# A change to a kernel

A Trainium2 kernel in raw Bass. Each change is traced through the code before it is run; then its result is given, and at the end why.

## The inputs

From the reference program:

~~~python
D_MODEL = 1024
BATCH = 1
SEQ = 256
DEPTH = 1
DEC_BATCH = 1
DEC_SEQ = 2048
PAST_LEN = 128
MIX_POOL = D_MODEL // 4
MIX_LRU = D_MODEL // 2
MIX_CONV = D_MODEL // 4
MIX_WIDTH = MIX_POOL + MIX_LRU + MIX_CONV
IN_COLS = MIX_POOL + 2 * MIX_LRU + 2 * MIX_CONV
POOL_WINDOWS = (2, 4, 8, 16)
POOL_GROUPS = len(POOL_WINDOWS)
POOL_GROUP_WIDTH = MIX_POOL // POOL_GROUPS
LRU_HEADS = 8
LRU_HEAD_DIM = MIX_LRU // LRU_HEADS
LRU_CONV_WIDTH = 4
RG_C = 8.0
CONV_WIDTH = 31
CONV_GROUPS = 4
N_EXPERTS = 16
CAPACITY_FACTOR = 2
D_FF_EXPERT = 11 * D_MODEL // 8
RMS_EPS = 1e-6
GN_EPS = 1e-5
kernel_name = 'hybrid_pool_rglru_conformer_ec_encoder'
~~~

The reference program's inputs, by name, type and shape:

~~~text
x_prompt: float32 [1, 256, 1024]
x_sample: float32 [1, 2048, 1024]
norm1_g: float32 [1, 1024]
w_in: float32 [1, 1024, 1792]
pool_w: float32 [1, 4, 64, 64]
pool_scale: float32 [1, 256]
lru_conv_w: float32 [1, 4, 512]
lru_conv_b: float32 [1, 512]
lru_wa: float32 [1, 2, 8, 64, 64]
lru_ba: float32 [1, 2, 512]
lru_wx: float32 [1, 2, 8, 64, 64]
lru_bx: float32 [1, 2, 512]
lru_lambda: float32 [1, 2, 512]
conv_dw_w: float32 [1, 31, 256]
conv_dw_b: float32 [1, 256]
conv_gn_g: float32 [1, 256]
conv_gn_b: float32 [1, 256]
conv_pw_w: float32 [1, 256, 256]
conv_pw_b: float32 [1, 256]
w_out: float32 [1, 1024, 1024]
norm2_g: float32 [1, 1024]
router_w: float32 [1, 1024, 16]
exp_w_gate: float32 [1, 16, 1024, 1408]
exp_w_up: float32 [1, 16, 1024, 1408]
exp_w_down: float32 [1, 16, 1408, 1024]
final_g: float32 [1024]
~~~

## The kernel

This version passes the check below. Parts that the changes do not touch are left out, as marked.

~~~python
from contextlib import ExitStack
import concourse.bass as bass
from concourse import mybir
F32 = mybir.dt.float32
F32R = mybir.dt.float32r
BF16 = mybir.dt.bfloat16
I32 = mybir.dt.int32
ALU = mybir.AluOpType
ACT = mybir.ActivationFunctionType
AX = mybir.AxisListType
P = 128
D = 1024
KD = D // P
SAMPLE, PROMPT = 2048, 256
T = SAMPLE + PROMPT
NT = T // P
ST = SAMPLE // P
PTL = PROMPT // P
E = 16
FF = 11 * D // 8
KF = FF // P
CAP_S = 2 * SAMPLE // E
CAP_P = 2 * PROMPT // E
SLOTS = CAP_S + CAP_P
NLRU = 4
RMS_EPS = 1e-6
GN_EPS = 1e-5
PAD = 16
ROW = PAD + SAMPLE + PAD + PROMPT + PAD
LO, HI = PAD, ROW - PAD
SEQ = [(PAD, SAMPLE), (PAD + SAMPLE + PAD, PROMPT)]
SEG = [(512 * s, PAD + 512 * s, 512) for s in range(SAMPLE // 512)] + [(SAMPLE, SEQ[1][0], PROMPT)]
NS = len(SEG)
# ... lines 34 to 45 left out
V_LRU = V_PSC + 2
L_CW, L_CB, L_BA, L_BX, L_LAM, L_N = 0, 4, 5, 7, 9, 11
# ... lines 48 to 54 left out
def wait(eng, sem, value):
    if isinstance(value, int) and value <= 0:
        return
    eng.wait_ge(sem, value)
def apart(eng, passed):
    eng.sem_inc(passed, 1)
class Steps:
    def __init__(self, eng, sem):
        self.eng, self.sem, self.base, self.n = eng, sem, 0, 0
    def done(self, ins):
        ins.then_inc(self.sem, 1)
        self.n += 1
    def wait(self):
        self.eng.wait_ge(self.sem, self.base + self.n)
    def link(self, ins):
        self.done(ins)
        self.wait()
    def enter(self, i, per):
        self.start = self.base + self.n
        self.base, self.n, self.per = self.start + i * per, 0, per
    def leave(self, count):
        assert self.n == self.per, (self.n, self.per)
        self.base, self.n = self.start + count * self.per, 0
def encoder_layer(nc, x, consts, vecs, norm1_g, w_in, pool_w, lru_wa, lru_wx, conv_pw_w, w_out,
                  norm2_g, router_w, w_gate, w_up, w_down, final_g, y):
    ctx = ExitStack()
    with ctx:
        sem_of = lambda name: ctx.enter_context(nc.semaphore(name))
        base = -(-nc.sbuf_base // 64) * 64
        limit = nc.sbuf_usable_end
        class Region:
            def __init__(self, at):
                self.at = at
            def take(self, name, shape, dt):
                size = 2 if dt == BF16 else 4
                for n in shape[1:]:
                    size *= n
                t = nc.alloc_sbuf_tensor_at(name, shape, dt, offset=self.at)
                self.at = -(-(self.at + size) // 32) * 32
                assert self.at <= limit, (name, self.at, limit)
                return t
# ... lines 96 to 106 left out
        sp = keep.take("sp", [P, 8, NLRU, 2], F32)
        vec_l = keep.take("vec_l", [P, L_N], F32)
        sp_l = keep.take("sp_l", [P, 2, 2], F32)
# ... lines 110 to 116 left out
        lower = Region(keep.at)
        normT = lower.take("normT", [P, KD, T], F32)
        w_ring_at = lower.at
        w_ring = lower.take("w_ring", [P, 2, KD, P], F32)
        bd_w = lower.take("bd_w", [P, 4, P], F32)
        bd_pool = lower.take("bd_pool", [P, 2, P], F32)
# ... lines 123 to 129 stand in the diff
        late = Region(limit - LATE)
        aff = late.take("aff", [P, NT, E], F32)
        slot_of = late.take("slot_of", [P, NT, E], F32)
        gate_parts = late.take("gate_parts", [P, NT, E, 3], BF16)
# ... lines 134 to 137 left out
        same_e = late.take("same_e", [P, P], F32R)
        found = late.take("found", [P, 2], F32R)
# ... lines 140 to 170 left out
        x_h = s5.take("x_h", [P, KD, SLOTS], F32R)
        x_l = s5.take("x_l", [P, KD, SLOTS], F32R)
        h_h = s5.take("h_h", [P, KF, SLOTS], F32R)
        h_l = s5.take("h_l", [P, KF, SLOTS], F32R)
        gathered = s5.take("gathered", [P, 3, D], F32)
# ... lines 176 to 185 left out
        ps = ctx.enter_context(nc.psum_tensor("ps", [P, 8, 512], F32))
# ... lines 187 to 192 left out
        passed = sem_of("passed")
# ... lines 194 to 197 left out
        act_step, dve_step, pool_step = sem_of("act_step"), sem_of("dve_step"), sem_of("pool_step")
        n1_xld = [sem_of(f"n1_xld{q}") for q in range(4)]
        n1_sd, n1_hr, n1_tr = sem_of("n1_sd"), sem_of("n1_hr"), sem_of("n1_tr")
        n1_eva, n1_evd = sem_of("n1_eva"), sem_of("n1_evd")
        sp_ready, sp_set, bf_set = sem_of("sp_ready"), sem_of("sp_set"), sem_of("bf_set")
        rows_zeroed = sem_of("rows_zeroed")
        w_ld = [sem_of(f"w_ld{p}") for p in range(2)]
        seg_full, seg_out = sem_of("seg_full"), sem_of("seg_out")
        glu = sem_of("glu")
        conv_done = sem_of("conv_done")
        mean_full, centred, gn_norm, gn_sil, gn_out = (sem_of(n) for n in
            ("mean_full", "centred", "gn_norm", "gn_sil", "gn_out"))
        squared, gn_aff = sem_of("squared"), sem_of("gn_aff")
# ... lines 211 to 218 stand in the diff
        wo_hi, wo_lo = sem_of("wo_hi"), sem_of("wo_lo")
        mi_ld = [sem_of(f"mi_ld{p}") for p in range(2)]
        s3x_ld = [sem_of(f"s3x_ld{p}") for p in range(2)]
# ... lines 222 to 228 left out
        th_ge, th_cnt, thr_ready, thr_wide = (sem_of(n) for n in ("th_ge", "th_cnt", "thr_ready", "thr_wide"))
# ... lines 230 to 235 left out
        x_got, x_tr, xh_done, xl_done = (sem_of(n) for n in ("x_got", "x_tr", "xh_done", "xl_done"))
# ... lines 237 to 240 left out
        (G_A0, G_G0, G_A1, G_G1, G_P0, G_P1, G_U, G_VAR0, G_GT, G_VAR1, G_PM0, G_PM1, G_PW0, G_PW1,
         G_LOOP) = range(15)
        PER_L = 6
        FIRST_W = [10, 12, 11, 13, 0, 1, 2, 6]
        FIRST_G = [G_A0, G_G0, G_A1, G_G1, G_P0, G_P1, G_U, G_GT]
        x_rows = lambda t: x[bass.ds(t * P, P), :]
        def wo_in(k):
# ... lines 248 to 253 stand in the diff
        YTR0 = 2
        YOUT0 = 2
        def over_tiles(e, body, step=None, per=0):
            for t in range(2):
                body(t, t, 0)
            with e.Fori(0, NT // 2 - 2) as i:
                if step:
                    step.enter(i, per)
                for p in range(2):
                    body(2 * i + 2 + p, p, i + 1)
                if step:
                    step.leave(NT // 2 - 2)
            for t in range(NT - 2, NT):
                body(t, t % 2, t // 2)
        def ring_tiles(e, body, step=None, per=0):
            for t in range(2):
                body(t, t, 0)
            with e.Fori(0, (NT - 2) // 4) as i:
# ... lines 272 to 275 left out
                if step:
                    step.leave((NT - 2) // 4)
        block = ctx.enter_context(nc.Block())
        @block.sync
        def _(sp_eng):
            e = sp_eng
# ... lines 282 to 301 stand in the diff
                        for g, src in ((0, lru_wa), (1, lru_wx)):
                            e.dma_start(bd_w[64 * h:64 * h + 64, 2 * d + g, 64 * h:64 * h + 64],
# ... lines 304 to 311 stand in the diff
                            pool_w[g, :, :]).then_inc(bdp_ld, 16)
            e.dma_start(pw_sb[:], conv_pw_w.rearrange("(k p) n -> p k n", p=P)).then_inc(bdp_ld, 16)
            bd_load(0)
            for n in range(2, 8):
                w_load(n, FIRST_W[n])
            def store_row(src, tile, s):
                for (c0, n), t0 in zip(SEQ, (0, SAMPLE)):
                    e.dma_start(mixed[bass.ds(tile * P, P), t0:t0 + n], rows[:, src, c0:c0 + n]
                                ).then_inc(mix_st[s], 16)
            e.wait_ge(seg_out, NS * (G_PM0 + 1))
            store_row(10, 0, 0)
            e.wait_ge(seg_out, NS * (G_PM1 + 1))
            store_row(11, 1, 1)
            e.wait_ge(seg_out, NS * (G_PW0 + 1))
            store_row(2, 6, 2)
            e.wait_ge(seg_out, NS * (G_PW1 + 1))
            store_row(4, 7, 3)
            with e.Fori(0, NLRU - 1) as l:
                for n, c in ((0, 3 + l), (1, 7 + l)):
                    e.wait_ge(seg_full, NS * (G_LOOP + PER_L * l - 1 + n))
                    apart(e, passed)
                    e.dma_start(w_ring[:, n, :, :], w_tile(c)).then_inc(w_ld[n], 16)
                e.wait_ge(seg_full, NS * (G_LOOP + PER_L * l + 4))
# ... lines 335 to 339 left out
            for k in range(KD):
                if k < 2:
                    e.wait_ge(seg_full, NS * (G_LOOP + PER_L * (NLRU - 2) + 5 + k))
# ... lines 343 to 353 left out
            def s3_load(t, p):
                wait(e, mi_lo, t - 1)
                apart(e, passed)
                e.dma_start(mix_in[:, p, :, :], mix_v[:, :, bass.ds(t * P, P)]).then_inc(mi_ld[p], 16)
                wait(e, s3_sd, t - 1)
                apart(e, passed)
                e.dma_start(s3_x[:, p, :], x_rows(t)).then_inc(s3x_ld[p], 16)
            def resid_store(t, p):
                e.wait_ge(resid_r, 2 * t + 2)
                apart(e, passed)
                e.dma_start(resid[bass.ds(t * P, P), :], s3_r[:, p, :]).then_inc(resid_st[p], 16)
            def tokens_store(t, p):
                e.wait_ge(s3_hr, t + 1)
                apart(e, passed)
                e.dma_start(tokens[bass.ds(t * P, P), :], s3_h[:, p, :]).then_inc(tok_st[p], 16)
            def chunk_src(ex, n):
                if n < 2 * KF:
                    w = (w_gate, w_up)[n % 2][bass.ds(ex, 1), :, (n // 2) * P:(n // 2 + 1) * P]
                    return w.rearrange("a (k p) n -> p (a k) n", p=P)
                w = w_down[bass.ds(ex, 1), :, (n - 2 * KF) * P:(n - 2 * KF + 1) * P]
                return w.rearrange("a (k p) n -> p (a k) n", p=P)
            def chunk_load(ex, n):
                k = KD if n < 2 * KF else KF
# ... lines 377 to 385 stand in the diff
            with e.Fori(0, NT // 2 - 1) as i:
                for p in range(2):
                    resid_store(2 * i + p, p)
                    s3_load(2 * i + p + 2, p)
# ... lines 390 to 404 left out
            def f_load(t, q):
                wait(e, f_y, t - 3)
                apart(e, passed)
                e.dma_start(fin_x[:, q, :], resid[bass.ds(t * P, P), :]).then_inc(fx_ld[q], 16)
            def f_store(t, p):
                e.wait_ge(f_y, t + 1)
                apart(e, passed)
                e.dma_start(y[bass.ds(t * P, P), :], fin_y[:, p, :]).then_inc(f_st[p], 16)
# ... lines 413 to 429 left out
        @block.gpsimd
        def _(pool):
            e = pool
# ... lines 433 to 447 stand in the diff
                    step.link(e.tensor_tensor(b[half, 2:ROW - 1], a[half, 1:ROW - 2],
                                              a[half, 3:ROW], ALU.add))
                else:
                    step.link(e.tensor_tensor(b[:, 2:ROW - 1], a[:, 1:ROW - 2], a[:, 3:ROW], ALU.add))
                    step.link(e.tensor_tensor(a[:, 4:ROW - 3], b[:, 2:ROW - 5], b[:, 6:ROW - 1], ALU.add))
                    step.link(e.tensor_tensor(b[half, 8:ROW - 7], a[half, 4:ROW - 11],
                                              a[half, 12:ROW - 3], ALU.add))
# ... lines 455 to 459 left out
                step.wait()
                step.link(e.tensor_scalar(a[:, LO:HI], a[:, LO:HI], cst[:, C_INVW + i:C_INVW + i + 1],
                                          None, ALU.mult))
                e.tensor_tensor(z[:, LO:HI], a[:, LO:HI], z[:, LO:HI], ALU.subtract).then_inc(pooled, 1)
                e.wait_ge(pooled, i + 1)
            e.wait_ge(gn_out, 2)
            e.wait_ge(seg_full, NS * (G_PW1 + 1))
            e.memset(rows[:, 0:6, PAD + SAMPLE:PAD + SAMPLE + PAD], 0.0).then_inc(rows_zeroed, 1)
            mid = slice(LO, HI)
            with e.Fori(0, NLRU) as l:
                e.wait_ge(ge_arg, l + 1)
                e.tensor_tensor(rows[:, 6, mid], rows[:, 6, mid], rows[:, 8, mid], ALU.mult).then_inc(ge_out, 1)
                for d in range(2):
                    e.wait_ge(seg_out, NS * (G_LOOP + PER_L * l + 2 * d + 2))
                    it = rows[:, 1 + 3 * d, mid]
                    e.tensor_tensor(it, it, rows[:, 9, mid], ALU.mult).then_inc(lru_i, 1)
                e.wait_ge(ge_sig, l + 1)
                e.tensor_tensor(rows[:, 8, mid], rows[:, 8, mid], rows[:, 6, mid], ALU.mult).then_inc(ge_out, 1)
            def gather(nx):
                e.wait_ge(list_ready, nx + 1)
                if not (isinstance(nx, int) and nx == 0):
                    e.wait_ge(x_tr, KD * nx)
# ... lines 482 to 487 left out
                e.wait_ge(x_got, 48 * nx + 48)
# ... lines 489 to 510 left out
        def _(act):
# ... lines 512 to 516 left out
            e.activation(sp[:, 1, :, :], sp[:, 0, :, :], ACT.Exp, scale=-1.0).then_inc(sp_ready, 1)
            def rms(x_ap, junk, which, q, ready):
                one = slice(q, q + 1)
                step.link(e.activation(junk, x_ap, ACT.Square, accum_out=ssq[:, which, one]))
                e.activation(sdev[:, which, one], ssq[:, which, one], ACT.Sqrt, bias=RMS_EPS,
                             scale=1.0 / D).then_inc(ready, 1)
            def n1_evac(t, p):
# ... lines 524 to 530 stand in the diff
                e.wait_ge(n1_xld[q], 16 * k + 16)
                rms(n1_x[:, q, :], n1_sq[:], 0, q, n1_sd)
                if not (isinstance(t, int) and t == 0):
                    n1_evac(t - 1, 1 - p)
            ring_tiles(e, n1_tile, step, 4)
            n1_evac(NT - 1, 1)
            def evac(g, row, func, between=(), **kw):
                for s, (t0, c0, n) in enumerate(SEG):
                    e.wait_ge(seg_full, NS * g + s + 1)
                    e.activation(rows[:, row, c0:c0 + n], ps[:, s, 0:n], func, **kw).then_inc(seg_out, 1)
# ... lines 541 to 544 left out
            def gn_square(i):
                for s, (t0, c0, n) in enumerate(SEG):
                    e.wait_ge(centred, NS * i + s + 1)
                    e.activation(rows[:, V[i], c0:c0 + n], rows[:, C[i], c0:c0 + n],
                                 ACT.Square).then_inc(squared, 1)
            def gn_scale(i):
                evac((G_VAR0, G_VAR1)[i], V[i], ACT.Ln, bias=GN_EPS)
                e.wait_ge(seg_out, NS * ((G_VAR0, G_VAR1)[i] + 1))
                e.activation(rows[:, V[i], LO:HI], rows[:, V[i], LO:HI], ACT.Exp, scale=-0.5
                             ).then_inc(gn_norm, 1)
            def gn_affine(i):
                g, b = vec[:, V_GNG + i:V_GNG + i + 1], vec[:, V_GNB + i:V_GNB + i + 1]
                e.wait_ge(gn_sil, i + 1)
                step.link(e.activation(rows[:, S[i], LO:HI], rows[:, C[i], LO:HI], ACT.Sigmoid,
                                       scale=g, bias=b))
                e.activation(rows[:, C[i], LO:HI], rows[:, C[i], LO:HI], ACT.Identity, scale=g, bias=b
                             ).then_inc(gn_aff, 1)
            e.wait_ge(rows_zeroed, 3)
# ... lines 563 to 573 left out
            evac(G_GT, 8, ACT.Identity, between=((0, lambda: gn_affine(0)), (3, lambda: gn_square(1))))
            gn_scale(1)
            evac(G_PM0, 10, ACT.Identity, scale=vec[:, V_PSC:V_PSC + 1])
            gn_affine(1)
            evac(G_PM1, 11, ACT.Identity, scale=vec[:, V_PSC + 1:V_PSC + 2])
            for i in range(2):
                e.wait_ge(gn_out, i + 1)
# ... lines 581 to 587 stand in the diff
                    e.wait_ge(wo_ld[k % 4], 16 * (k // 4 + 1))
                    e.activation(wo_h[:, k, :], wo_in(k), ACT.Copy).then_inc(wo_hi, 1)
            def lru_tile(l, last):
                at = lambda n: vec_l[:, n:n + 1]
# ... lines 592 to 623 stand in the diff
                    e.activation(r, r, ACT.Sqrt, scale=-1.0).then_inc(lru_s, 1)
                if last:
                    wo_high(4, 5, 6, 7)
                if not last:
                    e.wait_ge(u_conv, l + 1)
                    evac(G_LOOP + PER_L * l + 4, 7, ACT.Identity)
# ... lines 630 to 637 left out
            def mix_hi(t, p, k):
                e.wait_ge(mi_ld[p], 16 * k + 16)
                wait(e, out_full, 2 * (t - 1))
                e.activation(mix_h[:, p, :, :], mix_in[:, p, :, :], ACT.Copy).then_inc(mi_hi, 1)
            def s3_evac(t, p):
                e.wait_ge(s3_tr, t + 1)
                wait(e, rt_full, t - 1)
                e.activation(s3_hT[:, p, 0:4, :], ps[:, 4, :].rearrange("p (k n) -> p k n", n=P),
                             ACT.Identity).then_inc(s3_eva, 1)
# ... lines 647 to 658 left out
            def high(ex, m):
                e.wait_ge(raw_ld[m % RAW], 16 * (PER_SLOT * ex + m // RAW + 1))
                e.wait_ge(w_used, CHUNKS * ex + m + 1)
                k = KD if m % CHUNKS < 2 * KF else KF
                e.activation(w_h[:, m % SPLIT, 0:k * P], raw[:, m % RAW, 0:k * P], ACT.Copy
# ... lines 664 to 670 stand in the diff
                    n = P if b < 2 else CAP_P
                    ins = e.activation(y_rows_sb[0:n, b, 512 * half:512 * half + 512], ps[0:n, 5 + b, :],
                                       ACT.Copy, scale=gate_cur[0:n, b:b + 1])
                ins.then_inc(y_out, 1)
            def act_expert(ex, last):
                for n in range(CHUNKS):
# ... lines 677 to 684 left out
                    if 2 <= n <= 2 * KF and n % 2 == 0:
                        j = n // 2 - 1
                        e.wait_ge(rel, REL0 + PER_REL * ex + j + 1)
                        e.activation(h_h[:, j, :], hid[:, j % 2, :], ACT.Copy).then_inc(hh_done, 1)
# ... lines 689 to 707 left out
        def _(pe):
# ... lines 709 to 712 left out
            def turn(bank, src, cols=(0, 4)):
                for k in range(*cols):
                    c = (k - cols[0]) * P
                    ins = e.transpose(ps[:, bank, c:c + P], src(k), ident)
                return ins
            def n1_tile(t, p, k):
                e.wait_ge(n1_hr, t + 1)
# ... lines 720 to 728 stand in the diff
                for s, (t0, c0, n) in enumerate(SEG):
                    wait(e, seg_out, NS * (g - 1) + s + 1)
                    pairs = mats(s, t0, c0, n)
                    for m, (lhs, rhs) in enumerate(pairs):
# ... lines 733 to 741 stand in the diff
                                       start=k == 0, stop=k == KD - 1)
                    ins.then_inc(seg_full, 1)
                    for at, work in between:
                        if at == s:
                            work()
            def z_first(g, n, between=()):
                e.wait_ge(w_ld[n % 2], 16 * (n // 2 + 1))
                z_tile(g, n, between)
            def mean_of(i, *segs):
                e.wait_ge(conv_done, i + 1)
                for s in segs:
                    t0, c0, n = SEG[s]
                    q = NS * i + s
                    wait(e, centred, q - 2)
                    e.matmul(ps[:, 5 + q % 3, 0:n], mean_w, rows[:, (2, 4)[i], c0:c0 + n],
                             start=True, stop=True).then_inc(mean_full, 1)
            def var_of(i):
                for s, (t0, c0, n) in enumerate(SEG):
                    wait(e, seg_out, NS * ((G_VAR0, G_VAR1)[i] - 1) + s + 1)
# ... lines 761 to 767 stand in the diff
            z_first(G_U, 6)
            var_of(0)
            z_first(G_GT, 7, between=((0, lambda: mean_of(1, 0, 1, 2)), (1, lambda: mean_of(1, 3, 4))))
# ... lines 771 to 779 left out
            def lru_tile(l, last):
                e.wait_ge(u_conv, l + 1)
                e.wait_ge(bdw_ld, 16 * 8 * (l + 1))
                for d in range(2):
                    for k in range(2):
                        g = G_LOOP + PER_L * l + 2 * d + k
                        ins = segments(g, lambda s, t0, c0, n: [(bd_w[:, 2 * d + k, :], rows[:, 9, c0:c0 + n])])
                if not last:
                    for n in range(2):
                        e.wait_ge(w_ld[n], 16 * (4 + l + 1))
# ... lines 790 to 793 left out
            def out_half(t, p, h):
                cols = slice(512 * h, 512 * h + 512)
                n = 0
                for k in range(KD):
                    for lhs, rhs in ((mix_l, wo_h), (mix_h, wo_l), (mix_h, wo_h)):
                        n += 1
                        ins = e.matmul(ps[:, 2 * p + h, :], lhs[:, p, k, :], rhs[:, k, cols],
                                       start=n == 1, stop=n == 3 * KD)
                ins.then_inc(out_full, 1)
            def s3_turn(t, p):
                e.wait_ge(s3_hr, t + 1)
                wait(e, s3_eva, t)
                wait(e, s3_evd, t)
                src = lambda k: s3_h[:, p, k * P:(k + 1) * P]
                turn(4, src, (0, 4))
                turn(5, src, (4, 8)).then_inc(s3_tr, 1)
            def s3_logits(t, p):
                e.wait_ge(s3_eva, t + 1)
                e.wait_ge(s3_evd, t + 1)
                wait(e, logit_r, t)
                for k in range(KD):
                    ins = e.matmul(ps[:, 6, 0:E], s3_hT[:, p, k, :], router[:, k, :],
                                   start=k == 0, stop=k == KD - 1)
                ins.then_inc(rt_full, 1)
            def s3_tile(t, p, k):
                first = isinstance(t, int) and t == 0
                e.wait_ge(mi_lo, t + 1)
                wait(e, resid_r, 2 * (t - 1))
# ... lines 822 to 833 left out
            def count(mask):
                for c, tiles in ((0, range(ST)), (E, range(ST, NT))):
                    for t in tiles:
                        ins = e.matmul(ps[:, 7, c:c + E], ones_bf[:], mask[:, t, :],
                                       start=t == tiles[0], stop=t == tiles[-1])
                return ins
            e.wait_ge(aff_ready, 1)
            for h in range(2):
                e.transpose(ps[:, 7, h * P:(h + 1) * P],
# ... lines 843 to 851 stand in the diff
            ins.then_inc(thr_wide, 1)
            def ranks(mask):
                e.matmul(ps[:, 6, 0:NT * E], tri_bf[:], mask[:].rearrange("p t e -> p (t e)"),
                         start=True, stop=False, skip_group_check=True)
                for first, end in ((0, ST), (ST, NT)):
                    for t in range(first, end - 1):
                        n = end - 1 - t
                        ins = e.matmul(ps[:, 6, (t + 1) * E:end * E].rearrange("p (t e) -> p t e", e=E),
# ... lines 860 to 867 left out
            def slot_list(nx):
                e.wait_ge(oh_ready, 2 * nx + 2)
                wait(e, list_ready, nx)
                if not (isinstance(nx, int) and nx == 0):
                    e.wait_ge(xl_done, KD * nx)
                for b in range(3):
                    n = P if b < 2 else CAP_P
                    tiles = range(ST) if b < 2 else range(ST, NT)
                    for t in tiles:
                        c = b * P if b < 2 else 0
                        ins = e.matmul(ps[0:n, 4, 8 * b:8 * b + 5], onehot[:, t, c:c + n], moving[:, t, :],
                                       start=t == tiles[0], stop=t == tiles[-1])
                ins.then_inc(list_mm, 1)
            def x_turn(nx, k):
# ... lines 882 to 892 stand in the diff
                e.wait_ge(rel, REL0 + PER_REL * ex + KF + dd + 1)
                if dd % 4 == 0:
                    e.wait_ge(y_out, YOUT0 + 2 * ex + dd // 4)
                for b in range(3):
                    n = P if b < 2 else CAP_P
                    ins = e.transpose(ps[0:n, 5 + b, (dd % 4) * P:(dd % 4 + 1) * P],
                                      yT[:, dd % 2, b * P:b * P + n], ident)
                ins.then_inc(y_tr, 1)
            def pe_expert(ex, last):
                for n in range(CHUNKS):
# ... lines 903 to 906 left out
                    if n < 2 * KF:
                        j = n // 2
                        bank = 2 * (j % 2) + n % 2
                        if n == 0:
                            e.wait_ge(xl_done, KD * ex + KD)
# ... lines 912 to 914 left out
                        for k in range(KD):
                            for lhs, rhs in ((wl, x_h), (wh, x_l), (wh, x_h)):
                                m += 1
                                ins = e.matmul(ps[:, bank, 0:SLOTS], lhs(k), rhs[:, k, :],
                                               start=m == 1, stop=m == 3 * KD)
                    else:
# ... lines 921 to 929 left out
                        for k in range(KF):
                            if dd == 0 and k == KF - 1:
                                e.wait_ge(hl_done, KF * ex + KF)
                            for lhs, rhs in ((wl, h_h), (wh, h_l), (wh, h_h)):
                                m += 1
                                ins = e.matmul(ps[:, bank, 0:SLOTS], lhs(k), rhs[:, k, :],
                                               start=m == 1, stop=m == 3 * KF)
                    ins.then_inc(w_used, 1)
# ... lines 938 to 951 left out
        def _(dve):
# ... lines 953 to 959 left out
            def normed(out, x_ap, gain, which, q, before):
                one = slice(q, q + 1)
                step.link(e.reciprocal(rstd[:, which, one], sdev[:, which, one]))
                before()
                return e.scalar_tensor_tensor(out=out, in0=x_ap, scalar=rstd[:, which, one], in1=gain[:],
                                              op0=ALU.mult, op1=ALU.mult)
# ... lines 966 to 972 stand in the diff
                normed(n1_h[:, p, :], n1_x[:, q, :], gain_a, 0, q,
                       lambda: wait(e, n1_tr, t - 1)).then_inc(n1_hr, 1)
                if not (isinstance(t, int) and t == 0):
                    n1_evac(t - 1, 1 - p)
            ring_tiles(e, n1_tile, step, 4)
# ... lines 978 to 1000 left out
            e.tensor_scalar(S(5), S(7), 4.0, None, ALU.mult).then_inc(sp_set, 1)
            e.tensor_scalar(S(6), S(7), -8.0, None, ALU.mult).then_inc(sp_set, 1)
            mid = slice(LO, HI)
            V, C, G = (0, 3), (2, 4), (1, 5)
            def centre(i, *segs):
                for s in segs:
                    t0, c0, n = SEG[s]
# ... lines 1008 to 1010 left out
                    e.tensor_tensor(seg, seg, ps[:, 5 + q % 3, 0:n], ALU.subtract).then_inc(centred, 1)
            for i in range(2):
                e.wait_ge(seg_out, NS * (2 * i + 2))
                v, c = V[i], C[i]
                e.tensor_tensor(rows[:, v, mid], rows[:, v, mid], rows[:, 1, mid], ALU.mult).then_inc(glu, 1)
# ... lines 1016 to 1019 left out
                for k in range(1, 31):
                    ins = e.scalar_tensor_tensor(out=rows[:, c, mid], in0=rows[:, v, LO - 15 + k:HI - 15 + k],
# ... lines 1022 to 1025 left out
                    else:
                        ins.then_inc(conv_done, 1)
# ... lines 1028 to 1032 left out
            def lru_conv(l):
                at = lambda n: vec[:, bass.ds(V_LRU + l * L_N + n, 1)]
                u, c = rows[:, 7, :], rows[:, 9, mid]
                step.link(e.tensor_scalar(c, u[:, LO - 2:HI - 2], at(L_CW), at(L_CB), ALU.mult, ALU.add))
                for k in range(1, 4):
                    ins = e.scalar_tensor_tensor(out=c, in0=u[:, LO - 2 + k:HI - 2 + k], scalar=at(L_CW + k),
# ... lines 1039 to 1041 left out
                    else:
                        ins.then_inc(u_conv, 1)
            def gn_mult(i):
                e.wait_ge(gn_norm, i + 1)
                e.wait_ge(centred, NS * (i + 1))
# ... lines 1047 to 1057 left out
            e.wait_ge(seg_out, NS * (G_U + 1))
            e.wait_ge(pooled, 2)
            lru_conv(0)
            def wo_low(*ks):
                for k in ks:
                    e.wait_ge(wo_hi, k + 1)
# ... lines 1064 to 1083 stand in the diff
                    e.wait_ge(lru_i, 2 * l + d + 1)
                    step.link(e.tensor_tensor(r, r, it, ALU.mult))
                    for c0, n in SEQ:
                        cut = slice(c0, c0 + n) if d == 0 else slice(c0 + n - 1, c0 - 1, -1)
                        step.done(e.tensor_tensor_scan(rows[:, 3 * d + 1, cut], rows[:, 3 * d + 2, cut],
                                                       rows[:, 3 * d, cut], 0.0, ALU.mult, ALU.add))
                step.wait()
# ... lines 1091 to 1094 left out
                if last:
                    wo_low(4, 5, 6, 7)
                if not last:
                    e.wait_ge(seg_out, NS * (G_LOOP + PER_L * l + 5))
                    e.wait_ge(seg_full, NS * (G_LOOP + PER_L * l + 4))
# ... lines 1100 to 1106 stand in the diff
            def mix_low(t, p):
                e.wait_ge(mi_hi, t + 1)
                e.tensor_tensor(mix_l[:, p, :, :], mix_in[:, p, :, :], mix_h[:, p, :, :].bitcast(F32),
                                ALU.subtract).then_inc(mi_lo, 1)
            def s3_evac(t, p):
                e.wait_ge(s3_tr, t + 1)
                wait(e, rt_full, t - 1)
# ... lines 1114 to 1119 left out
            def s3_tile(t, p, k):
# ... lines 1121 to 1124 left out
                wait(e, resid_st[p], 16 * k)
# ... lines 1126 to 1133 left out
                def free():
                    wait(e, tok_st[p], 16 * k)
                    wait(e, s3_tr, t - 1)
# ... lines 1137 to 1147 left out
            e.tensor_tensor(aff[:], aff[:], spread(smax[:, 0, :], E), ALU.subtract).then_inc(sm_max, 1)
# ... lines 1149 to 1151 left out
            e.tensor_tensor(aff[:], aff[:], spread(smax[:, 1, :], E), ALU.mult).then_inc(aff_ready, 1)
# ... lines 1153 to 1159 left out
            step.done(e.memset(cand[:, 0, :], 1 << 29))
            step.done(e.memset(next_bit[:], 1 << 28))
            step.done(e.memset(two_bits[:], 3 << 28))
            step.done(e.tensor_copy(same_e[:], cst[:, C_SAME:C_SAME + P]))
            step.link(e.memset(aff_t[:, 2, :], -1.0))
            e.wait_ge(aff_turned, 1)
# ... lines 1166 to 1174 stand in the diff
                                              ALU.is_ge, ALU.add, accum_out=found[:, 0:1]))
                    e.tensor_scalar(over_t[:, 2, :], aff_t[:, 2, :], lim[:, 1:2], None,
                                    ALU.is_ge, ALU.add, accum_out=found[:, 1:2]).then_inc(th_ge, 1)
                    step.done(e.tensor_tensor(then, now, two_bits[:], ALU.bitwise_xor))
                    step.done(e.tensor_tensor(with_bit[:], now, next_bit[:], ALU.bitwise_or))
# ... lines 1180 to 1190 stand in the diff
            e.wait_ge(thr_wide, 1)
            step.link(e.tensor_copy(thr[:], ps[:, 6, 0:2 * E]))
            groups = ((slice(0, ST), slice(0, E), ST), (slice(ST, NT), slice(E, 2 * E), PTL))
            def compare(out, op, ready, lim):
                for tiles, cols, n in groups:
                    lims = lim[:, cols].unsqueeze(1).to_broadcast([P, n, E])
# ... lines 1197 to 1208 left out
            step.wait()
            step.link(e.tensor_tensor(chosen[:], chosen[:], same[:], ALU.mult))
            e.tensor_tensor(chosen[:], chosen[:], over[:], ALU.add).then_inc(rk_in, 1)
# ... lines 1212 to 1215 left out
            def low(ex, m):
                e.wait_ge(hi_done, CHUNKS * ex + m + 1)
                k = KD if m % CHUNKS < 2 * KF else KF
                e.tensor_tensor(w_l[:, m % SPLIT, 0:k * P], raw[:, m % RAW, 0:k * P],
                                w_h[:, m % SPLIT, 0:k * P].bitcast(F32), ALU.subtract).then_inc(lo_done, 1)
            def one_hots(nx):
                wait(e, list_mm, nx)
# ... lines 1223 to 1225 left out
                step.wait()
# ... lines 1227 to 1233 left out
            def read_list(nx):
                e.wait_ge(list_mm, nx + 1)
                wait(e, list_moved, 2 * nx)
                step.done(e.tensor_copy(list_sb[:, 0:2, 0:5],
                                        ps[:, 4, 0:16].rearrange("p (b c) -> p b c", c=8)[:, :, 0:5]))
                step.link(e.tensor_copy(list_sb[0:CAP_P, 2, 0:5], ps[0:CAP_P, 4, 16:21]))
                step.done(e.tensor_tensor(list_tmp[:], list_sb[:, :, 2], list_sb[:, :, 3], ALU.add))
                step.link(e.scalar_tensor_tensor(out=idx_next[:], in0=list_sb[:, :, 0], scalar=float(P),
                                                 in1=list_sb[:, :, 1], op0=ALU.mult, op1=ALU.add))
# ... lines 1243 to 1249 stand in the diff
                    if not (last and n + AHEAD >= CHUNKS):
                        low(ex, n + AHEAD)
                    if 2 <= n <= 2 * KF and n % 2 == 0:
                        j = n // 2 - 1
                        e.wait_ge(hh_done, HH0 + KF * ex + j + 1)
                        e.tensor_tensor(h_l[:, j, :], hid[:, j % 2, :], h_h[:, j, :].bitcast(F32),
                                        ALU.subtract).then_inc(hl_done, 1)
                    if n < 2 * KF and n % 2 == 1:
# ... lines 1258 to 1263 left out
                        e.tensor_tensor(hid[:, j % 2, :], u, sig[:, j % 2, :], ALU.mult).then_inc(rel, 1)
# ... lines 1265 to 1268 left out
                    if n >= 2 * KF:
# ... lines 1270 to 1272 left out
                        e.tensor_copy(yT[:, dd % 2, :], ps[:, 2 + dd % 2, 0:SLOTS]).then_inc(rel, 1)
# ... lines 1274 to 1290 left out
            def f_tile(t, q, k):
                p, before = q % 2, 2 * k + q // 2
                e.wait_ge(f_sd, t + 1)
                normed(fin_y[:, p, :], fin_x[:, q, :], gain_a, 2, q,
                       lambda: wait(e, f_st[p], 16 * before)).then_inc(f_y, 1)
# ... lines 1296 to 1352 left out
~~~

## The check

Each version is built for the chip and then run in the instruction-level simulator with its race detector on. The run must end, and the outputs must be finite and agree with the reference within bounds. A version can fail by a data race, a semaphore race, a deadlock, NaN or inf, wrong values, a read of memory that it has not written, or a refusal by the build. The simulator fills memory that was never written with NaN and refuses most reads of bytes that still belong to an earlier tile.

## Change 1, to the kernel above

~~~diff
--- before.py
+++ after.py
@@ -123,7 +123,7 @@
         pw_sb = lower.take("pw_sb", [P, 2, 256], F32)
         rows_at = lower.at
         rows = lower.take("rows", [P, 12, ROW], F32)
-        n1 = Region(rows_at)
+        n1 = Region(rows_at + 4 * ROW * 9)
         n1_x = n1.take("n1_x", [P, 4, D], F32)
         n1_h = n1.take("n1_h", [P, 2, D], F32)
         n1_sq = n1.take("n1_sq", [P, D], F32)
@@ -211,8 +211,7 @@
         pooled = sem_of("pooled")
         mix_st = [sem_of(f"mix_st{i}") for i in range(5)]
         u_conv = sem_of("u_conv")
-        gate_t, lru_m, lru_a, lru_nb, lru_s, lru_i = (sem_of(n) for n in
-            ("gate_t", "lru_m", "lru_a", "lru_nb", "lru_s", "lru_i"))
+        gate_t, lru_nb, lru_s, lru_i = (sem_of(n) for n in ("gate_t", "lru_nb", "lru_s", "lru_i"))
         ge_arg, ge_sig, ge_out = (sem_of(n) for n in ("ge_arg", "ge_sig", "ge_out"))
         lru_out = sem_of("lru_out")
         wo_ld = [sem_of(f"wo_ld{q}") for q in range(4)]
@@ -248,6 +247,8 @@
             if k % 4 < 2:
                 return w_ring[:, k % 4, :, :].rearrange("p k n -> p (k n)")
             return rows[:, 7, (k % 4 - 2) * D:(k % 4 - 1) * D]
+        def x_bank(nx, k):
+            return 0 if isinstance(nx, int) and nx == 0 and k % 2 else 4
         W_USED0 = SPLIT
         REL0 = PER_REL = KF + KD
         HH0 = 2
@@ -282,20 +283,24 @@
             e.dma_start(cst[:], consts).then_inc(cst_ld, 16)
             e.dma_start(vec[:], vecs).then_inc(cst_ld, 16)
             e.dma_start(gain_a[:], norm1_g.partition_broadcast(P)).then_inc(gain_a_ld, 16)
-            def n1_load(t, q):
-                wait(e, n1_hr, t - 3)
-                apart(e, passed)
-                e.dma_start(n1_x[:, q, :], x_rows(t)).then_inc(n1_xld[q], 16)
-            for t in range(6):
-                n1_load(t, t % 4)
-            with e.Fori(0, (NT - 6) // 4) as i:
-                for q in range(4):
-                    n1_load(4 * i + 6 + q, (q + 2) % 4)
             w_tile = lambda c: w_in.rearrange("(k p) n -> p k n", p=P)[:, :, bass.ds(c * P, P)]
             def w_load(n, c):
                 if n >= 2:
                     e.wait_ge(seg_full, NS * (FIRST_G[n - 2] + 1))
                 e.dma_start(w_ring[:, n % 2, :, :], w_tile(c)).then_inc(w_ld[n % 2], 16)
+            def n1_load(t, q):
+                wait(e, n1_hr, t - 3)
+                apart(e, passed)
+                e.dma_start(n1_x[:, q, :], x_rows(t)).then_inc(n1_xld[q], 16)
+            for t in range(4):
+                n1_load(t, t)
+            for n in range(2):
+                w_load(n, FIRST_W[n])
+            for t in (4, 5):
+                n1_load(t, t % 4)
+            with e.Fori(0, (NT - 6) // 4) as i:
+                for q in range(4):
+                    n1_load(4 * i + 6 + q, (q + 2) % 4)
             def bd_load(l):
                 for d in range(2):
                     for h in range(2):
@@ -304,8 +309,6 @@
                                         src[d, bass.ds(2 * l + h, 1), :, :].rearrange("a i j -> i (a j)")
                                         ).then_inc(bdw_ld, 16)
             e.wait_ge(bd_zeroed, 2)
-            for n in range(2):
-                w_load(n, FIRST_W[n])
             for g in range(4):
                 h = g % 2
                 e.dma_start(bd_pool[64 * h:64 * h + 64, g // 2, 64 * h:64 * h + 64],
@@ -377,9 +380,9 @@
                 e.dma_start(raw[:, n % RAW, 0:k * P].rearrange("p (k n) -> p k n", k=k),
                             chunk_src(ex, n)).then_inc(raw_ld[n % RAW], 16)
             e.wait_ge(wo_lo, KD)
+            s3_load(0, 0)
             e.dma_start(gain_b[:], norm2_g.partition_broadcast(P)).then_inc(gain_b_ld, 16)
             e.dma_start(router[:], router_w.rearrange("(k p) n -> p k n", p=P)).then_inc(gain_b_ld, 16)
-            s3_load(0, 0)
             s3_load(1, 1)
             for n in range(RAW):
                 chunk_load(0, n)
@@ -433,15 +436,17 @@
             step = Steps(e, pool_step)
             e.memset(bd_w[:], 0.0).then_inc(bd_zeroed, 1)
             e.memset(bd_pool[:], 0.0).then_inc(bd_zeroed, 1)
+            for c in (0, PAD + SAMPLE, ROW - PAD):
+                e.memset(rows[:, 0:9, c:c + PAD], 0.0).then_inc(rows_zeroed, 1)
             e.wait_ge(n1_tr, NT)
             for c in (0, PAD + SAMPLE, ROW - PAD):
-                e.memset(rows[:, :, c:c + PAD], 0.0).then_inc(rows_zeroed, 1)
+                e.memset(rows[:, 9:12, c:c + PAD], 0.0).then_inc(rows_zeroed, 1)
             half = slice(64, 128)
             Z, A, B = (10, 11), 6, 9
             for i in range(2):
                 z = rows[:, Z[i], :]
                 e.wait_ge(seg_out, NS * (G_P0 + i + 1))
-                e.wait_ge(rows_zeroed, 3)
+                e.wait_ge(rows_zeroed, 6)
                 a, b = rows[:, A, :], rows[:, B, :]
                 step.link(e.tensor_tensor(a[:, 1:ROW], z[:, 0:ROW - 1], z[:, 1:ROW], ALU.add))
                 if i == 0:
@@ -524,7 +529,7 @@
                 e.wait_ge(n1_tr, t + 1)
                 apart(e, passed)
                 e.activation(normT[:, 0:4, bass.ds(t * P, P)],
-                             ps[:, 2 * p, :].rearrange("p (k n) -> p k n", n=P), ACT.Identity
+                             ps[:, 4 + 2 * p, :].rearrange("p (k n) -> p k n", n=P), ACT.Identity
                              ).then_inc(n1_eva, 1)
             def n1_tile(t, q, k):
                 p = q % 2
@@ -581,7 +586,7 @@
                 evac(G_PW0 + i, C[i], ACT.Identity, bias=vec[:, V_PWB + i:V_PWB + i + 1])
             for s in (2, 3):
                 e.wait_ge(mix_st[s], 32)
-            e.wait_ge(rows_zeroed, 4)
+            e.wait_ge(rows_zeroed, 7)
             e.wait_ge(sp_set, 2)
             def wo_high(*ks):
                 for k in ks:
@@ -592,32 +597,32 @@
                 spc = lambda k, d: sp_l[:, k - 5, d:d + 1]
                 step.done(e.activation(vec_l[:], vec[:, bass.ds(V_LRU + l * L_N, L_N)], ACT.Identity))
                 step.done(e.activation(sp_l[:].unsqueeze(2), sp[:, 5:7, bass.ds(l, 1), :], ACT.Identity))
-                e.wait_ge(seg_out, NS * (G_LOOP + PER_L * l))
+                g0 = G_LOOP + PER_L * l
+                def gate(d, k):
+                    off = (L_BA, L_BX)[k]
+                    for s, (t0, c0, n) in enumerate(SEG):
+                        e.wait_ge(seg_full, NS * (g0 + 2 * d + k) + s + 1)
+                        e.activation(rows[:, 3 * d + k, c0:c0 + n], ps[:, s, 0:n], ACT.Sigmoid,
+                                     bias=at(off + d)).then_inc(seg_out, 1)
+                gate(0, 0)
+                e.wait_ge(seg_out, NS * g0)
                 step.link(e.activation(rows[:, 6, LO:HI], rows[:, 8, LO:HI], ACT.Square))
                 e.activation(rows[:, 6, LO:HI], rows[:, 6, LO:HI], ACT.Identity,
                              scale=GELU_K * 0.044715, bias=GELU_K).then_inc(ge_arg, 1)
-                for d in range(2):
-                    g0 = G_LOOP + PER_L * l + 2 * d
-                    for k, off in ((0, L_BA), (1, L_BX)):
-                        for s, (t0, c0, n) in enumerate(SEG):
-                            e.wait_ge(seg_full, NS * (g0 + k) + s + 1)
-                            e.activation(rows[:, 3 * d + k, c0:c0 + n], ps[:, s, 0:n], ACT.Sigmoid,
-                                         bias=at(off + d)).then_inc(seg_out, 1)
+                gate(0, 1)
+                if last:
+                    wo_high(0, 1)
+                gate(1, 0)
                 e.wait_ge(ge_out, 2 * l + 1)
                 e.activation(rows[:, 6, LO:HI], rows[:, 6, LO:HI], ACT.Sigmoid).then_inc(ge_sig, 1)
-                e.wait_ge(seg_out, NS * (G_LOOP + PER_L * l + 4))
+                if last:
+                    wo_high(2, 3)
+                gate(1, 1)
+                e.wait_ge(seg_out, NS * (g0 + 4))
                 for d in range(2):
                     r, ex = rows[:, 3 * d, LO:HI], rows[:, 3 * d + 2, LO:HI]
                     step.link(e.activation(ex, r, ACT.Exp, scale=spc(6, d)))
                     e.activation(r, r, ACT.Tanh, scale=spc(5, d)).then_inc(gate_t, 1)
-                if last:
-                    wo_high(0, 1)
-                for d in range(2):
-                    e.wait_ge(lru_m, 2 * l + d + 1)
-                    e.activation(rows[:, 3 * d + 2, LO:HI], rows[:, 3 * d, LO:HI], ACT.Identity,
-                                 scale=-1.0, bias=1.0).then_inc(lru_a, 1)
-                if last:
-                    wo_high(2, 3)
                 for d in range(2):
                     e.wait_ge(lru_nb, 2 * l + d + 1)
                     r = rows[:, 3 * d, LO:HI]
@@ -664,7 +669,7 @@
                              ).then_inc(hi_done, 1)
             def x_high(nx, k):
                 e.wait_ge(x_tr, KD * nx + k + 1)
-                e.activation(x_h[:, k, :], ps[:, 4, 0:SLOTS], ACT.Copy).then_inc(xh_done, 1)
+                e.activation(x_h[:, k, :], ps[:, x_bank(nx, k), 0:SLOTS], ACT.Copy).then_inc(xh_done, 1)
             def scaled_rows(ex, half):
                 e.wait_ge(y_tr, YTR0 + KD * ex + 4 * half + 4)
                 for b in range(3):
@@ -720,9 +725,22 @@
                 wait(e, n1_eva, t - 1)
                 wait(e, n1_evd, t - 1)
                 src = lambda k: n1_h[:, p, k * P:(k + 1) * P]
-                turn(2 * p, src, (0, 4))
-                turn(2 * p + 1, src, (4, 8)).then_inc(n1_tr, 1)
-            over_tiles(e, n1_tile)
+                turn(4 + 2 * p, src, (0, 4))
+                turn(5 + 2 * p, src, (4, 8)).then_inc(n1_tr, 1)
+            for t in range(2):
+                n1_tile(t, t, 0)
+            with e.Fori(0, NS - 1) as s:
+                for q in range(4):
+                    n1_tile(4 * s + q + 2, q % 2, 0)
+                    if q == 2:
+                        wait(e, n1_eva, 4 * s + 4)
+                        wait(e, n1_evd, 4 * s + 4)
+                        e.wait_ge(w_ld[0], 16)
+                        for k in range(KD):
+                            ins = e.matmul(ps[:, bass.ds(s, 1), :].rearrange("p a n -> p (a n)"),
+                                           w_ring[:, 0, k, :], normT[:, k, bass.ds(512 * s, 512)],
+                                           start=k == 0, stop=k == KD - 1)
+                        ins.then_inc(seg_full, 1)
             e.wait_ge(n1_eva, NT)
             e.wait_ge(n1_evd, NT)
             def segments(g, mats):
@@ -733,9 +751,11 @@
                         ins = e.matmul(ps[:, s, 0:n], lhs, rhs, start=m == 0, stop=m == len(pairs) - 1)
                     ins.then_inc(seg_full, 1)
                 return ins
-            def z_tile(g, n_tile, between=()):
+            def z_tile(g, n_tile, between=(), done=0):
                 slot = n_tile % 2 if isinstance(n_tile, int) else n_tile[1]
                 for s, (t0, c0, n) in enumerate(SEG):
+                    if s < done:
+                        continue
                     wait(e, seg_out, NS * (g - 1) + s + 1)
                     for k in range(KD):
                         ins = e.matmul(ps[:, s, 0:n], w_ring[:, slot, k, :], normT[:, k, t0:t0 + n],
@@ -761,7 +781,8 @@
                     e.wait_ge(squared, NS * i + s + 1)
                     e.matmul(ps[:, s, 0:n], mean_w, rows[:, (0, 3)[i], c0:c0 + n],
                              start=True, stop=True).then_inc(seg_full, 1)
-            for n, g in enumerate((G_A0, G_G0, G_A1, G_G1, G_P0)):
+            z_tile(G_A0, 0, done=NS - 1)
+            for n, g in ((1, G_G0), (2, G_A1), (3, G_G1), (4, G_P0)):
                 z_first(g, n)
             mean_of(0, 0, 1, 2)
             z_first(G_P1, 5, between=((2, lambda: mean_of(0, 3, 4)),))
@@ -843,9 +864,10 @@
                             aff[:, 8 * h:8 * h + 8, :].rearrange("p t e -> p (t e)"), ident)
             e.transpose(ps[0:PTL * E, 7, 2 * P:3 * P], aff[:, ST:NT, :].rearrange("p t e -> p (t e)"), ident
                         ).then_inc(aff_turned, 1)
-            with e.Fori(0, 30) as it:
-                e.wait_ge(th_ge, it + 1)
-                e.matmul(ps[:, 6, 0:2], same_e[:], found[:], start=True, stop=True).then_inc(th_cnt, 1)
+            with e.Fori(0, 5) as i:
+                for n in range(6):
+                    e.wait_ge(th_ge, 6 * i + n + 1)
+                    e.matmul(ps[:, 6, 0:2], same_e[:], found[:], start=True, stop=True).then_inc(th_cnt, 1)
             e.wait_ge(thr_ready, 2)
             for g in range(2):
                 ins = e.transpose(ps[:, 6, g * E:(g + 1) * E], thr_row[:, g, :], cst[0:E, C_IDENT:C_IDENT + E])
@@ -882,11 +904,13 @@
                 if k == 0:
                     e.wait_ge(list_ready, nx + 1)
                     e.wait_ge(x_got, 48 * nx + 48)
+                elif isinstance(nx, int) and nx == 0:
+                    wait(e, xl_done, k - 1)
                 else:
                     e.wait_ge(xl_done, KD * nx + k)
                 for b in range(3):
                     n = P if b < 2 else CAP_P
-                    ins = e.transpose(ps[:, 4, b * P:b * P + n], gathered[0:n, b, k * P:(k + 1) * P],
+                    ins = e.transpose(ps[:, x_bank(nx, k), b * P:b * P + n], gathered[0:n, b, k * P:(k + 1) * P],
                                       cst[0:n, C_IDENT:C_IDENT + n])
                 ins.then_inc(x_tr, 1)
             def y_turn(ex, dd):
@@ -966,7 +990,7 @@
             def n1_evac(t, p):
                 e.wait_ge(n1_tr, t + 1)
                 e.tensor_copy(normT[:, 4:8, bass.ds(t * P, P)],
-                              ps[:, 2 * p + 1, :].rearrange("p (k n) -> p k n", n=P)).then_inc(n1_evd, 1)
+                              ps[:, 5 + 2 * p, :].rearrange("p (k n) -> p k n", n=P)).then_inc(n1_evd, 1)
             def n1_tile(t, q, k):
                 p = q % 2
                 e.wait_ge(n1_sd, t + 1)
@@ -1064,20 +1088,15 @@
                     e.tensor_tensor(wo_l[:, k, :], wo_in(k), wo_h[:, k, :].bitcast(F32), ALU.subtract
                                     ).then_inc(wo_lo, 1)
             def lru_tile(l, last):
+                if last:
+                    wo_low(0, 1, 2, 3)
                 for d in range(2):
                     r, ex = rows[:, 3 * d, mid], rows[:, 3 * d + 2, mid]
                     e.wait_ge(gate_t, 2 * l + d + 1)
-                    e.scalar_tensor_tensor(out=r, in0=ex, scalar=1.0, in1=r, op0=ALU.add, op1=ALU.mult
-                                           ).then_inc(lru_m, 1)
-                if last:
-                    wo_low(0, 1)
-                for d in range(2):
-                    r = rows[:, 3 * d, mid]
-                    e.wait_ge(lru_a, 2 * l + d + 1)
+                    step.link(e.scalar_tensor_tensor(out=r, in0=ex, scalar=1.0, in1=r, op0=ALU.add, op1=ALU.mult))
+                    step.done(e.tensor_scalar(ex, r, -1.0, 1.0, ALU.mult, ALU.add))
                     e.scalar_tensor_tensor(out=r, in0=r, scalar=-2.0, in1=r, op0=ALU.add, op1=ALU.mult
                                            ).then_inc(lru_nb, 1)
-                if last:
-                    wo_low(2, 3)
                 for d in range(2):
                     r, it = rows[:, 3 * d, mid], rows[:, 3 * d + 1, mid]
                     e.wait_ge(lru_s, 2 * l + d + 1)
@@ -1100,7 +1119,7 @@
                     e.wait_ge(lru_i, 2 * l + 2)
                     lru_conv(l + 1)
             with e.Fori(0, NLRU - 1) as l:
-                step.enter(l, 10)
+                step.enter(l, 14)
                 lru_tile(l, False)
                 step.leave(NLRU - 1)
             lru_tile(NLRU - 1, True)
@@ -1166,9 +1185,10 @@
             step.done(e.tensor_copy(aff_t[:, 0:2, :], ps[:, 7, 0:2 * P].rearrange("p (h n) -> p h n", n=P)))
             step.link(e.tensor_copy(aff_t[0:PTL * E, 2, :], ps[0:PTL * E, 7, 2 * P:3 * P]))
             caps = cst[:, C_CAP:C_CAP + 2 * E:E]
-            with e.Fori(0, 15) as i:
-                step.enter(i, 14)
-                for p in range(2):
+            with e.Fori(0, 5) as i:
+                step.enter(i, 42)
+                for n in range(6):
+                    p = n % 2
                     now, then = cand[:, p, :], cand[:, 1 - p, :]
                     lim = now.bitcast(F32)
                     step.done(e.tensor_scalar(over_t[:, 0:2, :], aff_t[:, 0:2, :], lim[:, 0:1], None,
@@ -1180,11 +1200,11 @@
                     step.wait()
                     step.done(e.tensor_scalar(next_bit[:], next_bit[:], 1, None, ALU.logical_shift_right))
                     step.done(e.tensor_scalar(two_bits[:], two_bits[:], 1, None, ALU.logical_shift_right))
-                    e.wait_ge(th_cnt, 2 * i + p + 1)
+                    e.wait_ge(th_cnt, 6 * i + n + 1)
                     step.link(e.tensor_tensor(hit[:], ps[:, 6, 0:2], caps, ALU.is_ge))
                     apart(e, passed)
                     step.link(e.copy_predicated(then, hit[:], with_bit[:]))
-                step.leave(15)
+                step.leave(5)
             for g in range(2):
                 e.tensor_copy(thr_row[:, g, :], cand[0:E, 0, g:g + 1].bitcast(F32).to_broadcast([E, P])
                               ).then_inc(thr_ready, 1)
@@ -1243,7 +1263,7 @@
                 e.tensor_tensor(gate_next[:], list_tmp[:], list_sb[:, :, 4], ALU.add).then_inc(list_ready, 1)
             def x_low(nx, k):
                 e.wait_ge(xh_done, KD * nx + k + 1)
-                e.tensor_tensor(x_l[:, k, :], ps[:, 4, 0:SLOTS], x_h[:, k, :].bitcast(F32), ALU.subtract
+                e.tensor_tensor(x_l[:, k, :], ps[:, x_bank(nx, k), 0:SLOTS], x_h[:, k, :].bitcast(F32), ALU.subtract
                                 ).then_inc(xl_done, 1)
             def dve_expert(ex, last):
                 for n in range(CHUNKS):
~~~

### Trace

1. Hunks in order.
- `n1` now starts at row 9 of `rows`.
- `lru_m` and `lru_a` are deleted.
- `x_bank` is new and chooses PSUM bank 0 or 4.
- On sync, `w_load(0)` and `w_load(1)` move in among the `n1_load` calls, and `s3_load(0, 0)` moves ahead of the `gain_b` and `router` loads.
- The Pool pad memset is split over rows 0:9 and 9:12, so `rows_zeroed` targets become 6 and 7.
- n1 transposes and evacuations move to banks 4..7.
- ACT `lru_tile` is reordered around `gate(d, k)`.
- `x_high`, `x_turn` and `x_low` use `x_bank`.
- PE runs four segments of G_A0 inside the n1 loop, writing banks 0..3, and `z_tile` gets `done`.
- The threshold loop becomes 5 trips of 6.
- DVE `lru_tile` computes `ex` itself, and its step count goes from 10 to 14.

2. n1 placement. ROW = 16+2048+16+256+16 = 2352, so one row is 9408 bytes and rows 9..11 hold 28224. n1 takes 16384+8192+4096 = 28672, which is 448 bytes past `rows`. The `keep` total is left out, so this end cannot be compared with the limit by hand. The printed late buffers (`aff`, `slot_of`, `gate_parts`, `same_e`, `found`) serve a later stage, and no printed line writes them during n1.

3. Pads. Can the early memset of `rows[:, 0:9, ...]` hit n1? n1 begins at row 9, so it cannot. The 9:12 memsets follow `wait_ge(n1_tr, NT)`. That count means PE has read every `n1_h`, after DVE read `n1_x` (`n1_hr`) and ACT wrote `n1_sq` (`n1_sd`). Pool makes increments 3, then 6, then 7. ACT's unchanged wait for 3 covers rows 0..8, which hold the glu and conv operands. Rows 10 and 11 are read with their pads only by Pool, which waits for 6.

4. PE n1 loop. Tiles 0 and 1 come first; s = 0..3 and q = 0..3 give t = 4s+q+2, that is 2..17, each once, with parity q % 2. At s=0, q=2, tile 4 has been turned and PE waits for `n1_eva` and `n1_evd` of 4, so tiles 0..3 are in columns 0..511. At s=1 the wait is 8 for columns 512..1023; at s=3 it is 16 for 1536..2047. Could this deadlock? ACT and DVE evacuate tile 3 within their tile 4 bodies, which need `n1_tr` of 4. PE has already issued that, along with tile 4's turn, so both proceed. Output banks 0..3 are disjoint from the transpose banks 4..7. The register-selected bank is one full 2 KiB output, and the Trainium skill describes register-held PSUM offsets as something that reaches the chip.

5. G_A0 remainder. `z_tile(G_A0, 0, done=NS - 1)` handles s=4 in bank 4 after `n1_eva` and `n1_evd` reach NT, giving `seg_full` of 5. `w_load(2)` waits for that 5 before overwriting ring slot 0. `w_ld[0]` of 16 precedes the first use. For the next group at s=0, PE waits for `seg_out` of 1. This closes.

6. x banks, nx = 0. k=0 goes to bank 4. k=1 goes to bank 0 with no wait, and bank 0's old `out_half` data was consumed before `aff_ready`. k=2 waits for `xl_done` of 1, which frees bank 4. k=3 waits for 2, which frees bank 0. k=7 waits for 6. Expert 0's first gate matmul in bank 0 waits for `xl_done` of KD. The prologue and loop calls are left out.

7. Threshold loop. 5·6 = 30 rounds, with `th_cnt` targets 1..30. Seven steps times six is 42. The last n is 5, which writes `cand[:, 0]`, the slot read afterwards.

8. DVE `lru_tile`. Each d adds one link and one done, so 10+4 = 14, matching `enter`. `gate_t` still orders `ex` and `r`. The new `step.done(e.tensor_scalar(ex, r, ...))` reads `r`, and the next instruction overwrites `r` with no wait between. ACT's comparable pair, Exp reading `r` then Tanh writing it, uses a link. So this write-after-read is a second-rank suspicion. The scan's read of `ex` comes after a later `step.link`, which includes the done.

9. ACT `lru_tile`, order of gates. PE produces (0,0), (0,1), (1,0), (1,1), and ACT drains in that order. The rewrite of row 0 is ordered by `seg_full`, behind PE's `wait_ge(u_conv, l + 1)`, which follows DVE's previous tile. Moving `wait_ge(seg_out, NS * g0)` after gate(0,0) is harmless, since all the increments come from ACT in order.

10. What does gate(0,0) read? `bias=at(off + d)` is `vec_l[:, n:n + 1]`, here column L_BA = 5. Two instructions earlier the same engine issues `step.done(e.activation(vec_l[:], vec[...], ACT.Identity))`, followed by `step.done` for `sp_l`. `done` only increments `act_step`; it does not wait. Before the change, `step.link(... ACT.Square)` stood between those writes and the first gate, and its wait covered base + 3, both copies included. Now that link comes after `gate(0, 0)`.

11. Does another wait cover it? gate(0,0) has only `wait_ge(seg_full, NS * g0 + s + 1)`. At l=0, s=0 that is 71. PE increments it after `u_conv` and `bdw_ld`, neither of which depends on the `vec_l` copy of this trip. At l=1 the wait is 101, again with no edge from ACT's `act_step`. In the last tile, l=3, it is 161, the same. So every trip's first Sigmoid bias reads `vec_l` beside an unfinished write in the ordering graph. The Trainium skill, on the Vector engine's DRAIN, says a same-engine read-after-write needs a semaphore, and reports a stale per-partition operand on ScalarE as well. The `sp_l` copy in between is no wait. gate(0,1) onward are covered by the Square link.

12. wo ordering. DVE's `wo_low(0, 1, 2, 3)` needs `wo_hi` of 4. ACT supplies that after Pool's first `ge_out`, which needs nothing from DVE's last tile, so the printed lines show no cycle. The loads behind `wo_ld` for k = 2, 3 are left out. `lru_m` and `lru_a` lose their waits and increments together.

13. Weighing. The unordered `vec_l` write and gate(0,0) bias read is present on every schedule and met first, in the first LRU tile. The DVE write-after-read on `r` comes after it. Stale values would also be possible, but the detector should report the missing order first. The forecast is a data race on `vec_l`.

Verdict before the run: it fails with a data race (chance of passing: 7 in 100).

### Result

The version failed with a data race.

~~~text
RaceCondition: Single-core race (core 0)
READ(vec_l_60) without proper synchronization with prior op WRITE(vec_l_60) which is Activation instruction #143, but this READ is only synchronized with Activation instructions through #142.
Prior Instruction I-1323 : ACT Activation out=[dt.float32@vec_l_60_set:[[11, 128], [1, 11]]] in=[dt.float32@vec_50_set:R[Activation_tmp_1321][[116, 128], [1, 11]], 0, 1, 0] func=ActivationFunctionType.Identity  update:S[act_step]++1
Current Instruction I-1342 : ACT Activation wait:S[seg_full]>=R[Activation_tmp_1339] out=[dt.float32@rows_74_set+16:[[28224, 128], [1, 512]]] in=[dt.float32@ps_set:[[4096, 128], [1, 512]], dt.float32@vec_l_60_set+5:[[11, 128], [1, 1]], 1, 0] func=ActivationFunctionType.Sigmoid  update:S[seg_out]++1
~~~

## Trying a fix

Steps 10 and 11 found it: the READ is `gate(0, 0)`'s Sigmoid bias at `vec_l`+5, behind only `seg_full`; the WRITE is Activation #143, known only through #142. Linking the `sp_l` copy waits for both copies. Step 8's unguarded overwrite of `r` gets a link too.

~~~diff
--- before.py
+++ after.py
@@ -597,5 +597,5 @@
                 spc = lambda k, d: sp_l[:, k - 5, d:d + 1]
                 step.done(e.activation(vec_l[:], vec[:, bass.ds(V_LRU + l * L_N, L_N)], ACT.Identity))
-                step.done(e.activation(sp_l[:].unsqueeze(2), sp[:, 5:7, bass.ds(l, 1), :], ACT.Identity))
+                step.link(e.activation(sp_l[:].unsqueeze(2), sp[:, 5:7, bass.ds(l, 1), :], ACT.Identity))
                 g0 = G_LOOP + PER_L * l
                 def gate(d, k):
@@ -1095,5 +1095,5 @@
                     e.wait_ge(gate_t, 2 * l + d + 1)
                     step.link(e.scalar_tensor_tensor(out=r, in0=ex, scalar=1.0, in1=r, op0=ALU.add, op1=ALU.mult))
-                    step.done(e.tensor_scalar(ex, r, -1.0, 1.0, ALU.mult, ALU.add))
+                    step.link(e.tensor_scalar(ex, r, -1.0, 1.0, ALU.mult, ALU.add))
                     e.scalar_tensor_tensor(out=r, in0=r, scalar=-2.0, in1=r, op0=ALU.add, op1=ALU.mult
                                            ).then_inc(lru_nb, 1)
~~~

The wait after the `sp_l` copy covers both increments of `act_step`, so every gate sees a finished `vec_l`. `link` increments as often as `done`, so the DVE count stays 14 and ACT's stays as it was. Each new wait is for work already issued on its own engine, which brings no deadlock. What remains is a hidden fault: the earlier `wo_high` calls, whose loads are partly left out, or bank 0 in `x_turn`. Neither looks likely. Chance of passing: 85 in 100.

The patched version passed the check.

The run confirms that the patch cures the reported read, with step counts intact; the patched version was not run on a chip. It does not show whether the DVE link was needed. The reported read does not call for that link, while the printed ACT pair of Exp and Tanh links the same kind of read before an overwrite. The change's gate order stays.

## Why change 1 failed

The rule, from `Steps` in the code: `done` only raises the engine's step semaphore, and of its methods only `wait` and `link` make a later instruction on the engine depend on it. Before the change the same two `done` lines stood there, but `step.link` on the Square came before the first Sigmoid, and its wait counted all three instructions.

On a chip harm is unclear. The Trainium skill's Vector engine page reports stale per-partition operands in consecutive instructions, and one intervening DVE op removed that. Here the `sp_l` copy intervenes, on ScalarE.

The trace in hindsight. Steps 10 and 11 decided it: `done` against `link`, the lost cover of the Square link, and `seg_full` targets 71, 101 and 161, which recount correctly. Step 11 left out that the page it cites found one intervening DVE op enough, which weakens its support for harm on a chip but not for the checker's report. Step 8's doubt about the overwrite of `r` is not settled by these two runs: the failing run stopped at the earlier fault, and the patched version has a link there. Its pass does show that the checker accepts the 448 bytes past `rows` in step 2, the partly unseen `x_bank` callers in step 6 and the unseen loads behind `wo_ld` in step 12.

To carry over. When a block is moved ahead of a `link` or a `wait` on its engine, list which earlier instructions of that engine the wait was covering, `done` or not, and check each operand of the moved block against them, per-partition bias and scale included. Where the block reads or overwrites what one of them writes, or overwrites what one of them reads, look for another wait that covers it.
